# A change to a kernel

A Trainium2 kernel in raw Bass. Each change is traced through the code before it is run; then its result is given, and at the end why.

## The inputs

From the reference program:

~~~python
D_MODEL = 1024
BATCH = 1
SEQ = 512
DEPTH = 1
MEM_LEN = 256
MLA_HEADS = 8
MLA_Q_RANK = 256
MLA_KV_RANK = 128
MLA_NOPE = 64
MLA_ROPE = 32
MLA_V = 64
ROPE_THETA = 10000.0
SB_HEADS = 8
SB_HEAD_DIM = 64
X_HEADS = 4
X_HEAD_DIM = 128
D_FF = -(-8 * D_MODEL // (3 * 256)) * 256
Q_BLOCK = 128
EPS = 1e-6
SB_WIDTH = SB_HEADS * SB_HEAD_DIM
IN_SPLITS = (MLA_Q_RANK, MLA_KV_RANK, MLA_ROPE, SB_WIDTH, SB_WIDTH, SB_WIDTH, D_MODEL, D_MODEL)
D_IN = MLA_Q_RANK + MLA_KV_RANK + MLA_ROPE + 3 * SB_WIDTH + 2 * D_MODEL
kernel_name = "hybrid_mla_stickbreaking_gated_block"
_drawn_inputs = setup_inputs
def setup_inputs(seed: int = 0) -> dict:
    key = jax.random.key(seed)
    ks = jax.random.split(key, 24)
    def w(k, shape, fan_in):
        return jax.random.normal(k, shape, jnp.float32) * (fan_in ** -0.5)
    def gain(k, shape):
        return 1.0 + 0.01 * jax.random.normal(k, shape, jnp.float32)
    L = DEPTH
    return {
        "x": jax.random.normal(ks[0], (BATCH, SEQ, D_MODEL), jnp.float32),
        "mem": jax.random.normal(ks[1], (BATCH, MEM_LEN, D_MODEL), jnp.float32),
        "positions": jnp.broadcast_to(jnp.arange(SEQ, dtype=jnp.int32)[None, :], (BATCH, SEQ)),
        "g_mix": gain(ks[2], (L, D_MODEL)),
        "w_in": w(ks[3], (L, D_MODEL, D_IN), D_MODEL),
        "b_gate": 0.01 * jax.random.normal(ks[4], (L, 2, D_MODEL), jnp.float32),
        "g_q_lat": gain(ks[5], (L, MLA_Q_RANK)),
        "w_uq": w(ks[6], (L, MLA_Q_RANK, MLA_HEADS * (MLA_NOPE + MLA_ROPE)), MLA_Q_RANK),
        "g_kv_lat": gain(ks[7], (L, MLA_KV_RANK)),
        "w_ukv": w(ks[8], (L, MLA_KV_RANK, MLA_HEADS * (MLA_NOPE + MLA_V)), MLA_KV_RANK),
        "w_a_proj": w(ks[9], (L, MLA_HEADS * MLA_V, D_MODEL), MLA_HEADS * MLA_V),
        "w_b_proj": w(ks[10], (L, SB_WIDTH, D_MODEL), SB_WIDTH),
        "w_o": w(ks[11], (L, D_MODEL, D_MODEL), D_MODEL),
        "g_x": gain(ks[12], (L, D_MODEL)),
        "g_mem": gain(ks[13], (L, D_MODEL)),
        "w_xq": w(ks[14], (L, D_MODEL, X_HEADS * X_HEAD_DIM), D_MODEL),
        "w_xkv": w(ks[15], (L, D_MODEL, 2 * X_HEADS * X_HEAD_DIM), D_MODEL),
        "w_xo": w(ks[16], (L, X_HEADS * X_HEAD_DIM, D_MODEL), X_HEADS * X_HEAD_DIM),
        "g_ffn": gain(ks[17], (L, D_MODEL)),
        "w_gate": w(ks[18], (L, D_MODEL, D_FF), D_MODEL),
        "w_up": w(ks[19], (L, D_MODEL, D_FF), D_MODEL),
        "w_down": w(ks[20], (L, D_FF, D_MODEL), D_FF),
        "g_final": gain(ks[21], (D_MODEL,)),
    }
def setup_inputs(seed=0):
    import zlib
    import numpy as np
    out = dict(_drawn_inputs(seed))
    spreads = {}
    factors = {'g_mix': 8.0,
     'b_gate': 8.0,
     'g_q_lat': 8.0,
     'g_kv_lat': 8.0,
     'g_x': 8.0,
     'g_mem': 8.0,
     'g_ffn': 8.0,
     'g_final': 5.482}
    for name, (base, spread) in spreads.items():
        noise = np.random.default_rng([zlib.crc32(name.encode()), seed]).standard_normal(out[name].shape)
        drawn = base * np.exp(spread * noise) if base else spread * noise
        out[name] = __import__('jax').numpy.asarray(drawn.astype(out[name].dtype))
    for name, factor in factors.items():
        out[name] = (out[name] * factor).astype(out[name].dtype)
    return out
~~~

## The kernel

This version passes the check below. Parts that the changes do not touch are left out, as marked.

~~~python
from contextlib import ExitStack
import concourse.bass as bass
import numpy as np
from concourse import mybir
from concourse.alu_op_type import AluOpType as ALU
F32 = mybir.dt.float32
F32R = mybir.dt.float32r
I32 = mybir.dt.int32
ACT = mybir.ActivationFunctionType
AX_X = mybir.AxisListType.X
P = 128
S = 512
D = 1024
KD = D // P
MEM = 256
NH = 8
NOPE, ROPE, DV = 64, 32, 64
QK = NOPE + ROPE
QR, KVR = 256, 128
SBH, SBD = 8, 64
# ... lines 21 to 25 left out
SB_SCALE = SBD ** -0.5
# ... lines 27 to 29 left out
KB = 1024
NT = S // P
C_CQ, C_CKV, C_KR = 0, QR, QR + KVR
C_SBQ = C_KR + ROPE
C_SBK = C_SBQ + SBH * SBD
C_SBV = C_SBK + SBH * SBD
C_GA = C_SBV + SBH * SBD
U_CQ, U_SB, U_GATE, U_MERGE, U_WO, U_XV, U_XKQ, U_XO, U_FFN, U_DOWN, U_END = (
    0, 4, 16, 32, 40, 48, 52, 60, 64, 108, 132)
# ... lines 39 to 45 stand in the diff
OFF = (0, 512, 896, 1152)
CAUSAL = 1408
PT_STEP = 384
DOWN_K = (8, 8, 6)
R_MIX, R_X, R_MEM, R_FFN, R_FINAL, R_BIAS, R_Q, R_KV, R_ALL = 0, 8, 16, 24, 32, 40, 56, 58, 59
def build(nc, x, mem, positions, g_mix, w_in, b_gate, g_q_lat, w_uq, g_kv_lat, w_ukv, w_a_proj,
          w_b_proj, w_o, g_x, g_mem, w_xq, w_xkv, w_xo, g_ffn, w_gate, w_up, w_down, g_final,
          signed_freq, out):
    with ExitStack() as ctx:
# ... lines 55 to 61 left out
        h_hi = sb("h_hi", [P, KD, S], F32R, 0)
        h_lo = sb("h_lo", [P, KD, S], F32R, 16 * KB)
        xT = sb("xT", [P, KD, S], F32, 32 * KB)
# ... lines 65 to 73 left out
        rs = small("rs", S)
# ... lines 75 to 77 left out
        ident = small("ident", P)
# ... lines 79 to 82 left out
        gains = small("gains", 64)
# ... lines 84 to 91 left out
        gain_rows = area("gain_rows", [P, P], F32, 81)
# ... lines 93 to 97 left out
        wu_raw = area("wu_raw", [P, 2560], F32, 107)
# ... lines 99 to 104 left out
        q_hi = [area(f"q_hi{b}", [P, S], F32R, 32 + 4 * b) for b in range(2)]
        q_lo = [area(f"q_lo{b}", [P, S], F32R, 34 + 4 * b) for b in range(2)]
# ... lines 107 to 115 left out
        roped = area("roped", [P, S], F32, 89)
# ... lines 117 to 133 left out
        sp_hi = area("sp_hi", [P, CAUSAL], F32R, 33)
        sp_lo = area("sp_lo", [P, CAUSAL], F32R, 38.5)
        a_hi = area("a_hi", [P, CAUSAL], F32R, 44)
        a_lo = area("a_lo", [P, CAUSAL], F32R, 49.5)
# ... lines 138 to 140 left out
        ob_hi = area("ob_hi", [P, 4, S], F32R, 107)
        ob_lo = area("ob_lo", [P, 4, S], F32R, 91)
# ... lines 143 to 165 left out
        yT = area("yT", [P, 4, S], F32, 88)
        y_nat = area("y_nat", [P, NT, D], F32, 104)
        ps = [ctx.enter_context(nc.psum_tensor(f"ps{b}", [P, S], F32)) for b in range(8)]
        raw_in = [sem(f"raw_in{s}") for s in range(2)]
        hi_done = sem("hi_done")
        lo_done = sem("lo_done")
        unit_done = sem("unit_done")
# ... lines 173 to 179 stand in the diff
        x_T = sem("x_T")
        x_kept = sem("x_kept")
# ... lines 182 to 195 left out
        rope_ok, qk_hi_ok, qk_lo_ok, rope_lo_ok = map(sem, ("rope_ok", "qk_hi_ok", "qk_lo_ok", "rope_lo_ok"))
        s_mm, s_ok, e_ok, r_ok, p_ok = map(sem, ("s_mm", "s_ok", "e_ok", "r_ok", "p_ok"))
        t_mm, pt_hi_ok, pt_lo_ok = sem("t_mm"), sem("pt_hi_ok"), sem("pt_lo_ok")
        pv_mm, o_ok = sem("pv_mm"), sem("o_ok")
        pt_zero_ok, qs_zero_ok, sp_zero_ok = sem("pt_zero_ok"), sem("qs_zero_ok"), sem("sp_zero_ok")
# ... lines 201 to 204 left out
        pvb_mm, ob_hi_ok, ob_ok = sem("pvb_mm"), sem("ob_hi_ok"), sem("ob_ok")
# ... lines 206 to 216 left out
        y_ok, yT_mm, y_rs, y_left, y_right = map(sem, ("y_ok", "yT_mm", "y_rs", "y_left", "y_right"))
        def fl(ap):
            return ap.bitcast(F32)
# ... lines 220 to 227 left out
        def repeat(eng, first, n, body):
            with eng.Fori(first, first + n) as i:
                body(i)
# ... lines 231 to 237 left out
            def repeat(self, first, n, body, per):
                at = self.n
                with self.eng.Fori(first, first + n) as i:
                    self.off = (i - first) * per
                    body(i)
                assert self.n - at == per
                self.n, self.off = at + per * n, 0
        w_in_v = w_in[0].rearrange("(k p) n -> p k n", p=P)
        fills, u = [], U_SB + SB_FIRST
# ... lines 247 to 249 left out
        S_BANK, S_COL = (2, 2, 3, 7), (0, 256, 0, 0)
        P_AT = (0, 128, 384, 768)
        T_BANK, T_COL = (4, 4, 5, 6), (0, 128, 0, 0)
# ... lines 253 to 255 left out
        def _(sp):
            def load3(u, s, src, k, free=None):
                sp.wait_ge(lo_done, u - 1 if free is None else free)
                w = src.shape[2]
                sp.dma_start(raw[s][:, 0:k * w].rearrange("p (k n) -> p k n", k=k), src).then_inc(raw_in[s], 16)
            for n, (c, w) in enumerate(((C_CQ, P), (C_CQ + P, P), (C_CKV, P), (C_KR - NOPE, QK))):
# ... lines 262 to 272 stand in the diff
                for s in range(2):
                    load3(U_SB + 2 * i + s, s, cols(w_in_v, C_SBQ + 2 * P * i + P * s), KD)
            repeat(sp, 1, (U_MERGE - U_SB) // 2 - 1, in_pair)
            a_v = w_a_proj[0].rearrange("(k p) n -> p k n", p=P)
            b_v = w_b_proj[0].rearrange("(k p) n -> p k n", p=P)
            def merge(t):
                load3(U_MERGE + 2 * t, 0, cols(a_v, 2 * P * t, 2 * P), 4)
                load3(U_MERGE + 2 * t + 1, 1, cols(b_v, 2 * P * t, 2 * P), 4)
# ... lines 281 to 320 left out
        def _(pe):
# ... lines 322 to 325 left out
            def gemm(u, s, banks, kts, r_hi, r_lo, width=P, n=S, start=True, stop=True, k0=0, ready=None, free=None):
                pe.wait_ge(lo_done, u + 1)
                m = len(banks)
                for b, dst in enumerate(banks):
                    if free:
                        free(b)
                    for k in range(kts):
                        if ready and b == 0:
                            ready(k)
                        c = (k * m + b) * width
                        last = three(ps[dst][0:width, 0:n], w_hi[s][:, c:c + width], w_lo[s][:, c:c + width],
                                     r_hi[:, k0 + k, :], r_lo[:, k0 + k, :],
                                     start and k == 0, stop and k == kts - 1)
                last.then_inc(unit_done, 1)
            def statistic(n, squares):
# ... lines 341 to 348 stand in the diff
                if m >= 3:
                    pe.wait_ge(h_lo_ok, m - 2)
                for t in range(NT):
                    last = pe.transpose(ps[4 + m % 3][:, t * P:(t + 1) * P], x_nat[:, t, m * P:(m + 1) * P], ident[:, :])
                last.then_inc(x_T, 1)
            x_transposes(0)
            x_transposes(1)
            def first_units(units, k):
                for n in units:
# ... lines 358 to 360 left out
                    last = three(ps[n][0:w, :], first_hi[n][:, k * w:(k + 1) * w], first_lo[n][:, k * w:(k + 1) * w],
                                 h_hi[:, k, :], h_lo[:, k, :], k == 0, k == KD - 1)
                    if k == KD - 1:
                        last.then_inc(unit_done, 1)
            for k in range(KD):
# ... lines 366 to 369 left out
                if k >= 2:
# ... lines 371 to 389 stand in the diff
            v_lo_w = wu_lo[:, 1536:2560].rearrange("p (h d) -> p h d", h=NH)[:, :, NOPE:NOPE + DV]
            for t in range(NT):
                if t >= 2:
                    pe.wait_ge(va_lo_ok, t - 1)
                else:
                    pe.wait_ge(evac, 4)
                c = slice(t * P, (t + 1) * P)
                three(bank(2 + t % 2, NH), ckv_hi[:, c], ckv_lo[:, c], v_hi_w, v_lo_w, True, True).then_inc(va_mm, 1)
            def mla_proj(h):
                for k in range(2):
                    c = k * 768 + h * QK
                    last = three(ps[4][0:QK, :], wu_hi[:, c:c + QK], wu_lo[:, c:c + QK],
# ... lines 402 to 423 left out
            def mla_transposes(h):
# ... lines 425 to 429 left out
                for i in range(NT):
                    pe.wait_ge(p_ok, 4 * h + i + 1)
                    for j in range(i + 1):
                        c, at = T_COL[i] + j * P, P_AT[i] + j * P
                        last = pe.transpose(ps[T_BANK[i]][:, c:c + P], probs[:, at:at + P], ident[:, :])
                    if i >= 1:
                        last.then_inc(t_mm, 1)
            def pv(dst, v_hi_t, v_lo_t, h, r_hi, r_lo):
                c = slice(h // 2 * P, h // 2 * P + P)
                for j in range(NT):
                    last = three(ps[dst][:, Q0[j]:S], v_hi_t[:, j, c], v_lo_t[:, j, c], r_hi(j), r_lo(j), j == 0, j == NT - 1)
                return last
            def mla_pv(h):
                pe.wait_ge(pt_lo_ok, 4 * h + 4)
                if h == 0:
                    pe.wait_ge(pt_zero_ok, 2)
# ... lines 446 to 455 stand in the diff
                if h + 1 < NH:
# ... lines 457 to 464 stand in the diff
                for t in range(NT):
                    if t >= 2:
                        pe.wait_ge(vb_lo_ok, t - 1)
                    elif t == 0:
                        pe.wait_ge(o_ok, NH)
                    else:
                        pe.wait_ge(s_ok, 4 * NH)
                    for j in range(4):
                        last = pe.transpose(ps[6 + t % 2][:, j * P:(j + 1) * P], sbvT[:, j, t * P:(t + 1) * P], ident[:, :])
# ... lines 474 to 487 left out
            def sb_suffix(h):
                for n, j in enumerate((3, 2, 1, 0)):
                    pe.wait_ge(sp_lo_ok, 4 * h + n + 1)
                    w = S - Q0[j]
                    for part in (sp_hi, sp_lo):
                        last = pe.matmul(ps[2 + j][:, 0:w], neg_tri[:, :], part[:, OFF[j]:OFF[j] + w],
                                         start=False, stop=True, skip_group_check=True)
                        for k in range(j + 1, NT):
                            last = pe.matmul(ps[2 + j][:, Q0[k] - Q0[j]:w], neg_ones[:, :],
# ... lines 497 to 499 left out
            def sb_pv(h):
                pe.wait_ge(a_lo_ok, 4 * h + 4)
                if h >= 1:
                    pe.wait_ge(ob_ok, h)
                else:
                    pe.wait_ge(vb_lo_ok, NT)
                pv(6, vb_hi, vb_lo, h, lambda j: a_hi[:, OFF[j]:OFF[j] + S - Q0[j]],
# ... lines 507 to 517 stand in the diff
                    sb_scores(h)
                    sb_pv(h - 1)
                    filler(u)
                sb_suffix(h)
                filler(u + 1)
# ... lines 523 to 530 stand in the diff
                pe.wait_ge(evac, G_MERGE + 4 * t)
                gemm(U_MERGE + 2 * t + 1, 1, [2, 3], 4, ob_hi, ob_lo)
            repeat(pe, 1, 3, merge)
            def wo(i):
                for s in range(2):
                    pe.wait_ge(evac, G_WO - 1 + 2 * i + s)
# ... lines 537 to 541 left out
            for m in range(KD):
                for t in range(2):
                    c = m % 2 * MEM + t * P
                    last = pe.transpose(ps[4 + m // 2][:, c:c + P], mem_nat[:, t, m * P:(m + 1) * P], ident[:, :])
# ... lines 546 to 561 left out
            def x_keys(h):
                pe.wait_ge(evac, G_XKQ + 2 * h - 1)
                gemm(U_XKQ + 2 * h, 0, [0], KD, mn_hi, mn_lo, n=MEM)
# ... lines 565 to 588 left out
            def x_pv(h):
# ... lines 590 to 593 left out
                for j in range(2):
                    last = three(ps[6][:, :], xv_hi[:, j, c], xv_lo[:, j, c], xpT_hi[:, j, :], xpT_lo[:, j, :], j == 0, j == 1)
                last.then_inc(xpv_mm, 1)
            def xo_part(v, heads):
                s = v % 2
                for b in range(2):
                    for k in heads:
                        pe.wait_ge(xo_lo_ok, k + 1)
                        c = (2 * k + b) * P
                        last = three(ps[2 * s + b][:, :], w_hi[s][:, c:c + P], w_lo[s][:, c:c + P],
# ... lines 604 to 611 stand in the diff
            x_queries(1)
            x_transposes_of(0)
            x_keys(2)
# ... lines 615 to 678 left out
        def _(act):
# ... lines 680 to 686 left out
            def split_hi(u, s, n=1024, first=False):
                act.wait_ge(raw_in[s], 8 * (u - s))
                if not first:
                    act.wait_ge(unit_done, u - 1)
                act.activation(w_hi[s][:, 0:n], raw[s][:, 0:n], ACT.Copy).then_inc(hi_done, 1)
            def square(n, src):
                if n > 0 if isinstance(n, int) else True:
                    act.wait_ge(sq_added, n)
                act.activation(sq_tile[:, :].rearrange("p (a n) -> p a n", a=1), src, ACT.Square).then_inc(sq_ok, 1)
            def inv_rms(n, dst, size):
                act.preload_act_table_set("natural_log")
                act.wait_ge(stat_ok, n + 1)
                act.activation(dst, ps[7][:, :], ACT.Ln, scale=1.0 / size, bias=eps_c).then_inc(ln_ok, 1)
                act.wait_ge(ln_ok, n + 1)
                exp_and_ln()
# ... lines 702 to 710 stand in the diff
            def gained(dst, m, src, row, ok):
                act.activation(tile(dst, m), src, ACT.Copy, scale=col(gains, row + m)).then_inc(ok, 1)
            for m in range(KD):
                act.wait_ge(x_kept, m + 1)
                gained(h_hi, m, tile(xT, m), R_MIX, h_hi_ok)
                square(Q_X + m, tile(xT, m))
                if m in (1, 2):
                    split_first(m + 1)
                if m == 4:
# ... lines 720 to 730 stand in the diff
            act.activation(neg_ones[:, :], ones[:, :], ACT.Copy, scale=-1.0).then_inc(const_r, 1)
            for n in range(2):
                act.wait_ge(evac, n + 1)
                square(Q_CQ + n, tile(c_raw, n))
            act.wait_ge(evac, 3)
# ... lines 736 to 768 left out
            def mla_out(h):
                act.wait_ge(pv_mm, h + 1)
                rows = slice(h % 2 * DV, (h % 2 + 1) * DV)
                act.activation(oa[rows, h // 2, :], ps[6][rows, :], ACT.Copy).then_inc(o_ok, 1)
            def sb_stage_hi(h):
                rows = slice(h % 2 * SBD, (h % 2 + 1) * SBD)
                if h >= 2:
                    act.wait_ge(z_mm, 4 * (h - 1))
                if h % 2 == 0:
                    kb = h // 2 % 2
# ... lines 779 to 786 stand in the diff
                    act.wait_ge(s_ok, 4 * h + i + 1)
                    act.activation(p, p, ACT.Exp, bias=stat[:, i:i + 1], scale=-1.0,
                                   accum_out=stat[:, 8 + i:9 + i]).then_inc(e_ok, 1)
                act.wait_ge(r_ok, h + 1)
                act.wait_ge(e_ok, 4 * h + 4)
# ... lines 792 to 803 stand in the diff
                    sb_stage_hi(0)
                for i in range(NT):
                    act.wait_ge(t_mm, 3 * h + DONE[i])
                    if h >= 1 and i == 0:
                        act.wait_ge(pv_mm, h)
                    dst = pT[:, i * P:i * P + (i + 1) * PT_STEP].rearrange("p (j c) -> p j c", c=PT_STEP)[:, :, 0:P]
                    src = ps[T_BANK[i]][:, T_COL[i]:T_COL[i] + (i + 1) * P].rearrange("p (a n) -> p a n", a=i + 1)
                    act.activation(dst, src, ACT.Copy).then_inc(pt_hi_ok, 1)
            def softplus(h):
                for n, j in enumerate((3, 2, 1, 0)):
# ... lines 814 to 818 left out
                    steps.link(act.activation(st, ps[2 + j][:, d0:d0 + S - j * P], ACT.Abs))
# ... lines 820 to 826 stand in the diff
            for t in range(NT):
                act.wait_ge(vT_mm, t + 1)
                act.activation(vb_hi[:, t, :], ps[6 + t % 2][:, :], ACT.Copy).then_inc(vb_hi_ok, 1)
            def sb_out(h):
                act.wait_ge(pvb_mm, h + 1)
                rows = slice(h % 2 * SBD, (h % 2 + 1) * SBD)
# ... lines 833 to 870 left out
            act.wait_ge(mem_in, 16)
            for t in range(2):
                if t:
                    act.wait_ge(mem_sq, 1)
# ... lines 875 to 894 stand in the diff
            exp_and_ln()
            act.activation(stat_x[:, 4:6], stat_x[:, 4:6], ACT.Exp, scale=-0.5).then_inc(mem_rs, 1)
            def wo(i, first=False):
# ... lines 898 to 917 left out
            def x_keys(h):
                split_hi(U_XKQ + 2 * h + 1, 1)
                act.wait_ge(unit_done, U_XKQ + 2 * h + 1)
                act.activation(xk_hi[:, h, :], ps[0][:, 0:MEM], ACT.Copy).then_inc(xk_hi_ok, 1)
# ... lines 922 to 945 left out
            for h in range(XH):
# ... lines 947 to 950 left out
                if h + 2 < XH:
                    x_keys(h + 2)
                elif h + 2 == XH:
# ... lines 954 to 965 stand in the diff
                    m = 2 * i + b
                    if not (head and b == 0):
                        split_hi(U_FFN + 2 * m + 1, 1)
                    split_hi(U_FFN + 2 * m + 2, 0)
                    act.wait_ge(evac, G_FFN + 2 * m + 1)
# ... lines 971 to 976 left out
            for i in range(2):
                for k in range(4):
                    for j in range(3):
                        c = 3 * k + j + 1
                        if c < 12 or i == 0:
                            split_hi(U_DOWN + 12 * i + c, c % 2, P * DOWN_K[c % 3])
# ... lines 983 to 989 stand in the diff
                        act.activation(y_nat[:, t, 0:S], ps[2 + t][:, :], ACT.Copy).then_inc(y_ok, 1)
            act.wait_ge(stat_ok, N_X4 + 1)
            act.activation(stat[:, 0:4], ps[7][:, 0:4], ACT.Sqrt, scale=1.0 / D, bias=eps_c).then_inc(rs_ok, 1)
# ... lines 993 to 997 left out
        def _(pool):
# ... lines 999 to 1034 left out
            add_squares(Q_X, KD, 1, N_X)
            add_squares(Q_CQ, 2, 2, N_CQ)
# ... lines 1037 to 1062 stand in the diff
            add_squares(Q_X3, KD, 4, N_X3)
            add_squares(Q_X4, KD - 1, 5, N_X4)
        @block.vector
        def _(dve):
            steps = Steps(dve, dve_step)
            def split_lo(u, s, n=1024):
                dve.wait_ge(hi_done, u + 1)
                dve.tensor_tensor(w_lo[s][:, 0:n], raw[s][:, 0:n], fl(w_hi[s][:, 0:n]), ALU.subtract).then_inc(lo_done, 1)
# ... lines 1071 to 1082 left out
            def reduce_angles(unit):
                steps.link(dve.tensor_scalar(turns[r, :], ang[r, :], 1.0 / (2 * np.pi * unit), magic, ALU.mult, ALU.add))
                steps.link(dve.tensor_scalar(turns[r, :], turns[r, :], magic, unit, ALU.subtract, ALU.mult))
                for c in (c1, c2, c3):
                    steps.link(dve.scalar_tensor_tensor(out=ang[r, :], in0=turns[r, :], scalar=-c, in1=ang[r, :],
                                                        op0=ALU.mult, op1=ALU.add))
            dve.wait_ge(pos_in, 16)
            dve.wait_ge(freq_in, 16)
# ... lines 1091 to 1097 stand in the diff
                dve.wait_ge(x_T, m + 1)
                dve.tensor_copy(tile(xT, m), bank(4 + m % 3)).then_inc(x_kept, 1)
            x_keep(0)
            for m in range(KD):
# ... lines 1102 to 1108 left out
                if m == 5:
                    dve.wait_ge(wu_hi_ok, 1)
                    dve.tensor_tensor(wu_lo[:, :], wu_raw[:, :], fl(wu_hi[:, :]), ALU.subtract).then_inc(wu_lo_ok, 1)
            split_lo(4, 0)
            reduce_angles(1.0)
            pi32 = 3.1415925
# ... lines 1115 to 1120 stand in the diff
                    split_lo(5, 1)
                dve.wait_ge(unit_done, n + 1)
                dve.tensor_tensor(c_raw[:, n, :], ps[n][:, :], rs[:, :], ALU.mult).then_inc(evac, 1)
            dve.wait_ge(unit_done, 4)
            dve.tensor_tensor(c_raw[r, 3, :], ps[3][r, :], rs[r, :], ALU.mult).then_inc(evac, 1)
            dve.wait_ge(evac, 4)
# ... lines 1127 to 1129 left out
            steps.link(dve.tensor_tensor(swapped[r, :], swapped[r, :], sin_t[r, :], ALU.mult))
            steps.link(dve.tensor_tensor(roped[r, :], c_raw[r, 3, :], cos_t[r, :], ALU.mult))
            dve.tensor_tensor(roped[r, :], roped[r, :], swapped[r, :], ALU.add).then_inc(kr_ok, 1)
            def sb_epilogue(u):
# ... lines 1134 to 1140 stand in the diff
                dve.tensor_tensor(gates[:, u - U_GATE, :], ps[u % 2][:, :], rs[:, :], ALU.mult).then_inc(evac, 1)
            split_lo(6, 0)
            for n in range(3):
                row, which = (R_Q, R_Q + 1, R_KV)[n], (0, 0, 1)[n]
# ... lines 1145 to 1147 left out
            for n in range(3):
                dst, hi = ((cq_lo, cq_hi) if n < 2 else (ckv_lo, ckv_hi))
                dst, hi = (dst[:, n, :], hi[:, n, :]) if n < 2 else (dst[:, :], hi[:, :])
                dve.wait_ge(c_hi_ok, n + 1)
                dve.tensor_tensor(dst, c_norm[:, n, :], fl(hi), ALU.subtract).then_inc(c_lo_ok, 1)
            for b in range(2):
                dve.wait_ge(kr_hi_ok, b + 1)
# ... lines 1155 to 1164 stand in the diff
                dve.wait_ge(proj_mm, 2 * h + 1)
                if h >= 1:
                    dve.wait_ge(rope_lo_ok, h)
                else:
                    dve.wait_ge(kr_lo_ok, 2)
                dve.wait_ge(qk_hi_ok, 3 * h + 1)
                dve.stream_shuffle(swapped[r, :], ps[4][r, :], swap).then_inc(dve_rope, 1)
                dve.tensor_tensor(roped[r, :], ps[4][r, :], cos_t[r, :], ALU.mult).then_inc(dve_rope, 1)
# ... lines 1173 to 1178 stand in the diff
                if h % 2 == 0:
                    kb = h // 2 % 2
                    n += 1
                    dve.wait_ge(sq_stage_hi, n)
                    dve.tensor_tensor(ks_lo[kb][:, :], sbk[:, h // 2, :], fl(ks_hi[kb][:, :]), ALU.subtract).then_inc(sq_stage_lo, 1)
# ... lines 1184 to 1198 left out
            def sb_out_lo(h):
                rows = slice(h % 2 * SBD, (h % 2 + 1) * SBD)
                dve.wait_ge(ob_hi_ok, h + 1)
                dve.tensor_tensor(ob_lo[rows, h // 2, :], ps[6][rows, :], fl(ob_hi[rows, h // 2, :]), ALU.subtract).then_inc(ob_ok, 1)
            dve.wait_ge(pool_const, 6)
# ... lines 1204 to 1209 stand in the diff
                dve.memset(pT[:, base + 3 * PT_STEP + 256:base + 3 * PT_STEP + 384].bitcast(mybir.dt.uint32), 0).then_inc(pt_zero_ok, 1)
            for h in range(NH):
                for i in range(NT):
                    w = (i + 1) * P
                    dve.wait_ge(s_mm, 3 * h + DONE[i])
                    if h >= 1 and i == 0:
                        dve.wait_ge(t_mm, 3 * h)
                    dve.tensor_tensor_reduce(out=probs[:, P_AT[i]:P_AT[i] + w], in0=ps[S_BANK[i]][:, S_COL[i]:S_COL[i] + w],
                                             in1=mask_row[:, S - w:S], scale=-MLA_SCALE, scalar=3.0e38,
                                             op0=ALU.add, op1=ALU.min, accum_out=stat[:, i:i + 1]).then_inc(s_ok, 1)
                dve.wait_ge(e_ok, 4 * h + 4)
# ... lines 1221 to 1231 stand in the diff
                    hi = pT[:, v].rearrange("p (j c) -> p j c", c=PT_STEP)[:, :, 0:P]
                    lo = pT[:, 1664 + v.start:1664 + v.stop].rearrange("p (j c) -> p j c", c=PT_STEP)[:, :, 0:P]
                    src = ps[T_BANK[i]][:, T_COL[i]:T_COL[i] + (i + 1) * P].rearrange("p (a n) -> p a n", a=i + 1)
# ... lines 1235 to 1243 stand in the diff
            for t in range(NT):
                dve.wait_ge(vb_hi_ok, t + 1)
                dve.tensor_tensor(vb_lo[:, t, :], ps[6 + t % 2][:, :], fl(vb_hi[:, t, :]), ALU.subtract).then_inc(vb_lo_ok, 1)
            for h in range(SBH):
# ... lines 1248 to 1266 left out
                for n, j in enumerate((3, 2, 1, 0)):
# ... lines 1268 to 1270 left out
                    dve.tensor_tensor(a_lo[:, d:d + w], stick[:, S_AT[j]:S_AT[j] + w], fl(a_hi[:, d:d + w]), ALU.subtract).then_inc(a_lo_ok, 1)
                u = U_GATE + 2 * h + 1
                split_lo(u + 1, (u + 1) % 2)
# ... lines 1274 to 1301 stand in the diff
            def wo(i, first=False):
                for s in range(2):
                    m = 2 * i + s
                    if not (first and s == 0):
                        split_lo(U_WO + m + 1, (s + 1) % 2)
                    dve.wait_ge(unit_done, U_WO + m + 1)
# ... lines 1308 to 1322 left out
            def x_keys(h):
                split_lo(U_XKQ + 2 * h + 1, 1)
                dve.wait_ge(xk_hi_ok, h + 1)
                dve.tensor_tensor(xk_lo[:, h, :], ps[0][:, 0:MEM], fl(xk_hi[:, h, :]), ALU.subtract).then_inc(evac, 1)
# ... lines 1327 to 1348 left out
            for h in range(XH):
# ... lines 1350 to 1352 left out
                for j in range(2):
                    dve.wait_ge(xt_hi_ok, 2 * h + j + 1)
                    dve.tensor_tensor(xpT_lo[:, j, :], ps[4 + j][:, :], fl(xpT_hi[:, j, :]), ALU.subtract).then_inc(xt_lo_ok, 1)
                if h + 2 < XH:
                    x_keys(h + 2)
                elif h + 2 == XH:
                    split_lo(U_XO + 1, 1)
# ... lines 1360 to 1371 stand in the diff
                    m = 2 * i + b
                    if not (head and b == 0):
                        split_lo(U_FFN + 2 * m + 1, 1)
# ... lines 1375 to 1390 left out
            for i in range(2):
                for k in range(4):
                    for j in range(3):
                        c = 3 * k + j + 1
                        if c < 12 or i == 0:
# ... lines 1396 to 1401 stand in the diff
            for t in range(NT):
                dve.tensor_scalar(y_nat[:, t, 0:S], y_nat[:, t, 0:S], stat[:, 4 + t:5 + t], None, ALU.mult).then_inc(y_left, 1)
_INS = ["x", "mem", "positions", "g_mix", "w_in", "b_gate", "g_q_lat", "w_uq", "g_kv_lat", "w_ukv", "w_a_proj",
        "w_b_proj", "w_o", "g_x", "g_mem", "w_xq", "w_xkv", "w_xo", "g_ffn", "w_gate", "w_up", "w_down", "g_final"]
# ... lines 1406 to 1419 left out
~~~

## The check

Each version is built for the chip and then run in the instruction-level simulator with its race detector on. The run must end, and the outputs must be finite and agree with the reference within bounds. A version can fail by a data race, a semaphore race, a deadlock, NaN or inf, wrong values, a read of memory that it has not written, or a refusal by the build. The simulator fills memory that was never written with NaN and refuses most reads of bytes that still belong to an earlier tile.

## Change 1, to the kernel above

~~~diff
--- before.py
+++ after.py
@@ -39,7 +39,7 @@
 G_CQ, G_SB, G_GATE, G_MERGE, G_WO, G_XKQ, G_XO, G_FFN, G_DOWN, G_END = (
     0, 4, 16, 32, 48, 56, 64, 72, 116, 124)
 SB_FIRST = 3
-SB_FILL = (1, 1, 1, 1, 1, 1, 1, 2)
+SB_FILL = (2, 1, 1, 1, 1, 1, 1, 1)
 Q_X, Q_CQ, Q_X2, Q_X3, Q_X4 = 0, 8, 10, 18, 26
 N_X, N_CQ, N_CKV, N_X2, N_X3, N_X4 = 0, 1, 2, 3, 4, 5
 Q0 = (0, 128, 256, 256)
@@ -173,7 +173,7 @@
         evac = sem("evac")
         more_in = [sem(f"more_in{n}") for n in range(2)]
         x_in = [sem(f"x_in{t}") for t in range(NT)]
-        gains_in, pos_in, wu_in, mem_in, y_out = map(sem, ("gains_in", "pos_in", "wu_in", "mem_in", "y_out"))
+        gain_mix_in, gains_in, pos_in, wu_in, mem_in, y_out = map(sem, ("gain_mix_in", "gains_in", "pos_in", "wu_in", "mem_in", "y_out"))
         pool_const = sem("pool_const")
         const_r = sem("const_r")
         gains_T, gains_ok = sem("gains_T"), sem("gains_ok")
@@ -262,11 +262,14 @@
                 dst = (raw + raw_more)[n][:, 0:KD * w].rearrange("p (k n) -> p k n", k=KD)
                 sp.dma_start(dst, cols(w_in_v, c, w)).then_inc((raw_in + more_in)[n], 16)
                 if n == 0:
-                    rows = ((g_mix[0], R_MIX, 8), (g_x[0], R_X, 8), (g_mem[0], R_MEM, 8), (g_ffn[0], R_FFN, 8),
-                            (g_final, R_FINAL, 8), (b_gate[0].rearrange("a n -> (a n)"), R_BIAS, 16),
-                            (g_q_lat[0], R_Q, 2), (g_kv_lat[0], R_KV, 1))
-                    for src, row, count in rows:
-                        sp.dma_start(gain_rows[row:row + count, :], src.rearrange("(k p) -> k p", p=P)).then_inc(gains_in, 16)
+                    sp.dma_start(gain_rows[0:8, :], g_mix[0].rearrange("(k p) -> k p", p=P)).then_inc(gain_mix_in, 16)
+            rows = ((g_x[0], R_X, 8), (g_mem[0], R_MEM, 8), (g_ffn[0], R_FFN, 8), (g_final, R_FINAL, 8),
+                    (b_gate[0].rearrange("a n -> (a n)"), R_BIAS, 16), (g_q_lat[0], R_Q, 2), (g_kv_lat[0], R_KV, 1))
+            for src, row, count in rows:
+                sp.dma_start(gain_rows[row:row + count, :], src.rearrange("(k p) -> k p", p=P)).then_inc(gains_in, 16)
+            sp.dma_start(wu_raw[:, 0:1536].rearrange("p (k n) -> p k n", k=2),
+                         w_uq[0].rearrange("(k p) n -> p k n", p=P)).then_inc(wu_in, 16)
+            sp.dma_start(wu_raw[:, 1536:2560], w_ukv[0]).then_inc(wu_in, 16)
             for s in range(2):
                 load3(U_SB + s, s, cols(w_in_v, C_SBQ + P * s), KD, free=s + 1)
             def in_pair(i):
@@ -341,8 +344,8 @@
                 pe.wait_ge(sq_added, squares)
                 pe.matmul(ps[7][:, :], ones[:, :], sq_sum[:, :], start=True, stop=True).then_inc(stat_ok, 1)
             pe.wait_ge(pool_const, 4)
-            pe.wait_ge(gains_in, 16 * 8)
-            pe.transpose(ps[7][:, 0:R_ALL], gain_rows[0:R_ALL, :], ident[0:R_ALL, 0:R_ALL]).then_inc(gains_T, 1)
+            pe.wait_ge(gain_mix_in, 16)
+            pe.transpose(ps[7][:, 0:8], gain_rows[0:8, :], ident[0:8, 0:8]).then_inc(gains_T, 1)
             for t in range(NT):
                 pe.wait_ge(x_in[t], 16)
             def x_transposes(m):
@@ -371,19 +374,22 @@
                     first_units((2, 3), k - 2)
             pe.wait_ge(gains_ok, 1)
             statistic(N_X, Q_CQ)
+            pe.wait_ge(gains_in, 16 * 7)
+            pe.transpose(ps[6][:, 0:R_ALL], gain_rows[0:R_ALL, :], ident[0:R_ALL, 0:R_ALL]).then_inc(gains_T, 1)
             first_units((2, 3), KD - 2)
             first_units((2, 3), KD - 1)
-            def filler(u):
-                pe.wait_ge(evac, u - 1)
-                gemm(u, u % 2, [u % 2], KD, h_hi, h_lo)
-            filler(4)
+            def filler(u, b=None, read_out=None):
+                pe.wait_ge(evac, u - 1 if read_out is None else read_out)
+                gemm(u, u % 2, [u % 2 if b is None else b], KD, h_hi, h_lo)
+            pe.wait_ge(x_kept, KD)
+            gemm(4, 0, [4], KD, h_hi, h_lo)
             pe.wait_ge(rs_ok, 1)
             statistic(N_CQ, Q_X2)
             pe.wait_ge(sq_kv_ok, 1)
-            pe.wait_ge(x_kept, KD)
+            pe.wait_ge(gains_ok, 2)
             pe.matmul(ps[6][:, :], ones[:, :], sq_kv[:, :], start=True, stop=True).then_inc(stat_ok, 1)
-            filler(5)
-            filler(6)
+            gemm(5, 1, [5], KD, h_hi, h_lo)
+            filler(6, read_out=1)
             pe.wait_ge(wu_lo_ok, 1)
             pe.wait_ge(c_lo_ok, 3)
             v_hi_w = wu_hi[:, 1536:2560].rearrange("p (h d) -> p h d", h=NH)[:, :, NOPE:NOPE + DV]
@@ -446,10 +452,10 @@
                 pv(6, va_hi, va_lo, h, lambda j: pT[:, j * PT_STEP + Q0[j]:j * PT_STEP + S],
                    lambda j: pT[:, 1664 + j * PT_STEP + Q0[j]:1664 + j * PT_STEP + S]).then_inc(pv_mm, 1)
             pe.wait_ge(c_lo_ok, 3)
+            pe.wait_ge(evac, 6)
             mla_proj(0)
+            filler(7, read_out=2)
             for h in range(NH):
-                if h == 0:
-                    filler(fills[0][0])
                 mla_scores(h)
                 if h >= 1:
                     mla_pv(h - 1)
@@ -457,8 +463,7 @@
                     if h == 0:
                         pe.wait_ge(qk_lo_ok, 2)
                     mla_proj(h + 1)
-                if h >= 1:
-                    filler(fills[h][0])
+                filler(fills[h][-1])
                 mla_transposes(h)
             def v_transposes():
                 pe.wait_ge(evac, G_GATE)
@@ -507,11 +512,10 @@
                    lambda j: a_lo[:, OFF[j]:OFF[j] + S - Q0[j]]).then_inc(pvb_mm, 1)
             pe.wait_ge(qs_zero_ok, 1)
             sb_scores(0)
-            filler(fills[NH - 1][1])
+            filler(U_GATE)
             mla_pv(NH - 1)
-            filler(U_GATE)
             v_transposes()
-            pe.wait_ge(sp_zero_ok, 1)
+            pe.wait_ge(sp_zero_ok, 2)
             for h in range(SBH):
                 u = U_GATE + 2 * h
                 if h >= 1:
@@ -523,8 +527,7 @@
             pe.wait_ge(oa_lo_ok, 2)
             gemm(U_MERGE, 0, [0, 1], 4, oa_hi, oa_lo, free=lambda b: pe.wait_ge(evac, G_MERGE - 1 + b))
             sb_pv(SBH - 1)
-            pe.wait_ge(ob_ok, SBH)
-            gemm(U_MERGE + 1, 1, [2, 3], 4, ob_hi, ob_lo)
+            gemm(U_MERGE + 1, 1, [2, 3], 4, ob_hi, ob_lo, ready=lambda k: pe.wait_ge(ob_ok, 2 * k + 2))
             def merge(t):
                 pe.wait_ge(evac, G_MERGE + 4 * t - 2)
                 gemm(U_MERGE + 2 * t, 0, [0, 1], 4, oa_hi, oa_lo)
@@ -604,8 +607,8 @@
                                      xo_hi[:, k, :], xo_lo[:, k, :], k == 0, k == XH - 1)
                     if heads[-1] == XH - 1:
                         last.then_inc((xo_mm, unit_done)[b], 1)
+            x_keys(0)
             pe.wait_ge(h_lo_ok, 2 * KD)
-            x_keys(0)
             x_queries(0)
             x_keys(1)
             x_scores(0)
@@ -702,9 +705,6 @@
                 act.activation(dst, dst, ACT.Exp, scale=-0.5).then_inc(rs_ok, 1)
             for t in range(NT):
                 act.dma_start(x_nat[:, t, :], x[0, t * P:(t + 1) * P, :]).then_inc(x_in[t], 16)
-            act.dma_start(wu_raw[:, 0:1536].rearrange("p (k n) -> p k n", k=2),
-                          w_uq[0].rearrange("(k p) n -> p k n", p=P)).then_inc(wu_in, 16)
-            act.dma_start(wu_raw[:, 1536:2560], w_ukv[0]).then_inc(wu_in, 16)
             split_first(0)
             split_first(1)
             act.wait_ge(gains_ok, 1)
@@ -720,11 +720,11 @@
                     act.wait_ge(wu_in, 32)
                     act.activation(wu_hi[:, :], wu_raw[:, :], ACT.Copy).then_inc(wu_hi_ok, 1)
             split_hi(4, 0, first=True)
+            inv_rms(N_X, rs[:, :], D)
             act.wait_ge(trig_arg, 1)
             r = slice(NOPE, QK)
             act.activation(sin_t[r, :], ang[r, :], ACT.Sin).then_inc(trig_ok, 1)
             act.activation(cos_t[r, :], turns[r, :], ACT.Sin, bias=half_pi_c[r, :]).then_inc(trig_ok, 1)
-            inv_rms(N_X, rs[:, :], D)
             split_hi(5, 1, first=True)
             act.wait_ge(pool_const, 4)
             act.activation(neg_tri[:, :], scratch[:, :], ACT.Copy).then_inc(const_r, 1)
@@ -779,8 +779,8 @@
                     act.activation(ks_hi[kb][:, :], sbk[:, h // 2, :], ACT.Copy).then_inc(sq_stage_hi, 1)
                 act.activation(qs_hi[h % 2][rows, :], sbq[rows, h // 2, :], ACT.Copy).then_inc(sq_stage_hi, 1)
             stage_hi(0)
+            split_hi(8, 0)
             stage_rope_hi(0)
-            split_hi(8, 0)
             for h in range(NH):
                 for i in range(NT):
                     p = probs[:, P_AT[i]:P_AT[i] + (i + 1) * P]
@@ -792,12 +792,11 @@
                 for i in range(NT):
                     p = probs[:, P_AT[i]:P_AT[i] + (i + 1) * P]
                     act.activation(p, p, ACT.Copy, scale=stat[:, 12 + i:13 + i]).then_inc(p_ok, 1)
-                if h >= 1:
-                    mla_out(h - 1)
                 if h + 1 < NH:
                     stage_hi(h + 1)
                 if h >= 1:
-                    split_hi(fills[h][0] + 1, (fills[h][0] + 1) % 2)
+                    mla_out(h - 1)
+                split_hi(fills[h][-1] + 1, (fills[h][-1] + 1) % 2)
                 if h + 1 < NH:
                     stage_rope_hi(h + 1)
                 else:
@@ -820,7 +819,6 @@
                     steps.link(act.activation(st, st, ACT.Exp, scale=-1.0))
                     act.activation(st, st, ACT.Ln, bias=one_c).then_inc(l_ok, 1)
             S_AT = (0, 512, 896, 1152)
-            split_hi(U_GATE, 0)
             softplus(0)
             split_hi(U_GATE + 1, 1)
             mla_out(NH - 1)
@@ -875,20 +873,17 @@
                 act.activation(mem_junk[:, :], mem_nat[:, t, :], ACT.Square, accum_out=stat_x[:, 4 + t:5 + t]).then_inc(mem_sq, 1)
             sb_out(SBH - 1)
             act.wait_ge(evac, G_MERGE)
-            def merge(t, first=False):
-                if not first:
-                    split_hi(U_MERGE + 2 * t + 1, 1)
+            def merge(t):
                 for part in range(2):
                     for b in range(2):
                         g = tile(gates, 8 * part + 2 * t + b)
                         act.activation(g, g, ACT.Sigmoid, bias=col(gains, R_BIAS + 8 * part + 2 * t + b)).then_inc(sig_ok, 1)
-                split_hi(U_MERGE + 2 * t + 2, 0)
+                for s in range(2):
+                    split_hi(U_MERGE + 2 * t + 2 + s, s)
                 for b in range(2):
                     act.wait_ge(m_ok, 2 * t + b + 1)
                     act.activation(tile(m_hi, 2 * t + b), tile(gates, 2 * t + b), ACT.Copy).then_inc(m_hi_ok, 1)
-            merge(0, first=True)
-            repeat(act, 1, 3, merge)
-            split_hi(U_WO + 1, 1)
+            repeat(act, 0, 4, merge)
             act.preload_act_table_set("natural_log")
             act.wait_ge(mem_sq, 2)
             steps.link(act.activation(stat_x[:, 4:6], stat_x[:, 4:6], ACT.Ln, scale=1.0 / D, bias=eps_c))
@@ -954,12 +949,15 @@
                     split_hi(U_XO + 1, 1)
                 x_out(h)
             for v in range(4):
-                split_hi(U_XO + v + 2, v % 2)
+                if v == 0:
+                    split_hi(U_XO + 2, 0)
                 for b in range(2):
                     m = 2 * v + b
                     act.wait_ge(evac, G_XO + m + 1)
                     gained(h_hi, m, tile(xT, m), R_FFN, h_hi_ok)
                     square(Q_X3 + m, tile(xT, m))
+                if v >= 1:
+                    split_hi(U_XO + v + 2, v % 2)
             inv_rms(N_X3, rs[:, :], D)
             def ffn(i, head=False):
                 for b in range(2):
@@ -983,7 +981,8 @@
                     m = 4 * i + k
                     act.wait_ge(evac, G_DOWN + m + 1)
                     square(Q_X4 + m, tile(xT, m))
-                    act.activation(yT[:, k, :], xT[:, m, :], ACT.Copy, scale=gains[:, R_FINAL + m:R_FINAL + m + 1]).then_inc(y_ok, 1)
+                    if m + 1 < KD:
+                        act.activation(yT[:, k, :], xT[:, m, :], ACT.Copy, scale=gains[:, R_FINAL + m:R_FINAL + m + 1]).then_inc(y_ok, 1)
                 if i == 0:
                     act.wait_ge(yT_mm, 1)
                     for t in range(NT):
@@ -1037,26 +1036,25 @@
             for h in range(NH):
                 pool.wait_ge(dve_rope, 2 * h + 2)
                 if h:
-                    pool.wait_ge(rope_lo_ok, h)
+                    pool.wait_ge(rope_ok, h)
                 else:
                     pool.wait_ge(sum_clear, 3)
                 r = slice(NOPE, QK)
                 steps.link(pool.tensor_tensor(swapped[r, :], swapped[r, :], sin_t[r, :], ALU.mult))
                 pool.tensor_tensor(roped[r, :], roped[r, :], swapped[r, :], ALU.add).then_inc(rope_ok, 1)
-                pool.wait_ge(rope_ok, h + 1)
-                pool.wait_ge(qk_hi_ok, 3 * h + 3)
-                pool.tensor_tensor(q_lo[h % 2][r, :], roped[r, :], fl(q_hi[h % 2][r, :]), ALU.subtract).then_inc(rope_lo_ok, 1)
-            pool.wait_ge(rope_lo_ok, NH)
+            pool.wait_ge(rope_ok, NH)
             pool.wait_ge(proj_mm, 2 * NH)
             for b in range(2):
                 other = slice((1 - b) * SBD, (2 - b) * SBD)
                 pool.memset(qs_hi[b][other, :].bitcast(mybir.dt.uint32), 0)
                 last = pool.memset(qs_lo[b][other, :].bitcast(mybir.dt.uint32), 0)
             last.then_inc(qs_zero_ok, 1)
-            pool.wait_ge(pv_mm, NH)
-            for part in (sp_hi, sp_lo, a_hi, a_lo):
-                last = pool.memset(part[:, OFF[3]:OFF[3] + P].bitcast(mybir.dt.uint32), 0)
-            last.then_inc(sp_zero_ok, 1)
+            for parts, used, count, own in (((sp_hi, sp_lo), s_mm, 3 * NH, qs_zero_ok), ((a_hi, a_lo), pv_mm, NH, sp_zero_ok)):
+                pool.wait_ge(used, count)
+                pool.wait_ge(own, 1)
+                for part in parts:
+                    last = pool.memset(part[:, OFF[3]:OFF[3] + P].bitcast(mybir.dt.uint32), 0)
+                last.then_inc(sp_zero_ok, 1)
             pool.wait_ge(z_mm, 4 * SBH)
             pool.dma_start(mem_nat[:, :, :], mem[0].rearrange("(t p) d -> p t d", p=P)).then_inc(mem_in, 16)
             add_squares(Q_X2, KD, 3, N_X2)
@@ -1091,7 +1089,7 @@
             steps.link(dve.tensor_copy(turns[r, :], pos_i[r, :]))
             steps.link(dve.tensor_scalar(ang[r, :], turns[r, :], consts[r, 3:4], None, ALU.mult))
             dve.wait_ge(gains_T, 1)
-            dve.tensor_copy(gains[:, 0:R_ALL], ps[7][:, 0:R_ALL]).then_inc(gains_ok, 1)
+            dve.tensor_copy(gains[:, 0:8], ps[7][:, 0:8]).then_inc(gains_ok, 1)
             split_first(0)
             split_first(1)
             def x_keep(m):
@@ -1115,6 +1113,8 @@
             steps.link(dve.tensor_scalar(ang[r, :], ang[r, :], pi32, -pi32, ALU.min, ALU.max))
             dve.scalar_tensor_tensor(out=turns[r, :], in0=ang[r, :], scalar=-1.0, in1=ang[r, :], op0=ALU.mult,
                                      op1=ALU.min).then_inc(trig_arg, 1)
+            dve.wait_ge(gains_T, 2)
+            dve.tensor_copy(gains[:, 8:R_ALL], ps[6][:, 8:R_ALL]).then_inc(gains_ok, 1)
             dve.wait_ge(rs_ok, 1)
             for n in range(3):
                 if n == 2:
@@ -1134,7 +1134,8 @@
                 n = u - U_SB
                 dve.wait_ge(unit_done, u + 1)
                 dst = (sbq, sbk, sbvT)[n // 4][:, n % 4, :]
-                dve.scalar_tensor_tensor(out=dst, in0=ps[u % 2][:, :], scalar=SB_SCALE if n < 4 else 1.0,
+                b = u if u in (4, 5) else u % 2
+                dve.scalar_tensor_tensor(out=dst, in0=ps[b][:, :], scalar=SB_SCALE if n < 4 else 1.0,
                                          in1=rs[:, :], op0=ALU.mult, op1=ALU.mult).then_inc(evac, 1)
             def gate_epilogue(u):
                 dve.wait_ge(unit_done, u + 1)
@@ -1155,10 +1156,10 @@
                 dve.tensor_tensor(k_lo[b][r, :], roped[r, :], fl(k_hi[b][r, :]), ALU.subtract).then_inc(kr_lo_ok, 1)
             dve.wait_ge(sq_kv_ok, 1)
             sb_epilogue(4)
+            sb_epilogue(5)
             for t in range(NT):
                 dve.wait_ge(va_hi_ok, t + 1)
                 dve.tensor_tensor(va_lo[:, t, :], ps[2 + t % 2][:, :], fl(va_hi[:, t, :]), ALU.subtract).then_inc(va_lo_ok, 1)
-            sb_epilogue(5)
             split_lo(7, 1)
             def stage_lo(h):
                 b = h % 2
@@ -1173,6 +1174,9 @@
                 dve.tensor_tensor(q_lo[b][0:NOPE, :], ps[4][0:NOPE, :], fl(q_hi[b][0:NOPE, :]), ALU.subtract).then_inc(qk_lo_ok, 1)
                 dve.wait_ge(qk_hi_ok, 3 * h + 2)
                 dve.tensor_tensor(k_lo[b][0:NOPE, :], ps[5][0:NOPE, :], fl(k_hi[b][0:NOPE, :]), ALU.subtract).then_inc(qk_lo_ok, 1)
+            def stage_rope_lo(h):
+                dve.wait_ge(qk_hi_ok, 3 * h + 3)
+                dve.tensor_tensor(q_lo[h % 2][r, :], roped[r, :], fl(q_hi[h % 2][r, :]), ALU.subtract).then_inc(rope_lo_ok, 1)
             def sb_stage_lo(h):
                 rows = slice(h % 2 * SBD, (h % 2 + 1) * SBD)
                 n = h + (h + 1) // 2
@@ -1204,6 +1208,8 @@
             stage_lo(0)
             split_lo(8, 0)
             sb_epilogue(6)
+            stage_rope_lo(0)
+            sb_epilogue(7)
             dve.wait_ge(const_r, 2)
             dve.wait_ge(c_hi_ok, 3)
             for base in (0, 1664):
@@ -1221,11 +1227,12 @@
                 dve.reciprocal(stat[:, 12:16], stat[:, 8:12]).then_inc(r_ok, 1)
                 if h + 1 < NH:
                     stage_lo(h + 1)
-                u = fills[h][0]
-                if h >= 1:
-                    split_lo(u + 1, (u + 1) % 2)
+                u = fills[h][-1]
+                split_lo(u + 1, (u + 1) % 2)
                 if h + 1 == NH:
                     sb_stage_lo(0)
+                else:
+                    stage_rope_lo(h + 1)
                 for i in range(NT):
                     dve.wait_ge(pt_hi_ok, 4 * h + max(i + 1, 2))
                     v = slice(i * P, i * P + (i + 1) * PT_STEP)
@@ -1235,9 +1242,7 @@
                     dve.tensor_tensor(lo, src, fl(hi), ALU.subtract).then_inc(pt_lo_ok, 1)
                 sb_epilogue(u)
             sb_mask(0)
-            split_lo(U_GATE, 0)
             sb_softplus(0)
-            sb_epilogue(fills[NH - 1][1])
             split_lo(U_GATE + 1, 1)
             dve.wait_ge(o_ok, NH)
             gate_epilogue(U_GATE)
@@ -1274,28 +1279,23 @@
                 gate_epilogue(u)
             split_lo(U_MERGE + 1, 1)
             sb_out_lo(SBH - 1)
-            def merge(t, first=False):
-                if not first:
-                    split_lo(U_MERGE + 2 * t + 1, 1)
+            def merge(t):
                 for part in range(2):
-                    if part == 1:
-                        split_lo(U_MERGE + 2 * t + 2, 0)
                     dve.wait_ge(unit_done, U_MERGE + 2 * t + 1 + part)
                     dve.wait_ge(sig_ok, 4 * t + 2 + 2 * part)
                     for b in range(2):
                         g = tile(gates, 8 * part + 2 * t + b)
                         dve.tensor_tensor(g, bank(2 * part + b), g, ALU.mult).then_inc(evac, 1)
+                    split_lo(U_MERGE + 2 * t + 2 + part, part)
                 for b in range(2):
                     dve.wait_ge(evac, G_MERGE + 4 * t + 3 + b)
                     dve.tensor_tensor(tile(gates, 2 * t + b), tile(gates, 2 * t + b), tile(gates, 8 + 2 * t + b), ALU.add).then_inc(m_ok, 1)
                 for b in range(2):
                     dve.wait_ge(m_hi_ok, 2 * t + b + 1)
                     dve.tensor_tensor(tile(m_lo, 2 * t + b), tile(gates, 2 * t + b), fl(tile(m_hi, 2 * t + b)), ALU.subtract).then_inc(m_lo_ok, 1)
-            merge(0, first=True)
-            repeat(dve, 1, 3, merge)
+            repeat(dve, 0, 4, merge)
             def residual(m, b):
                 dve.tensor_tensor(tile(xT, m), bank(b), tile(xT, m), ALU.add).then_inc(evac, 1)
-            split_lo(U_WO + 1, 1)
             dve.wait_ge(mem_rs, 1)
             for t in range(2):
                 dve.tensor_scalar(mem_nat[:, t, :], mem_nat[:, t, :], stat_x[:, 4 + t:5 + t], None, ALU.mult).then_inc(mem_n, 1)
@@ -1360,12 +1360,14 @@
                 dve.wait_ge(xo_hi_ok, h + 1)
                 dve.tensor_tensor(xo_lo[:, h, :], ps[6][:, :], fl(xo_hi[:, h, :]), ALU.subtract).then_inc(xo_lo_ok, 1)
             for v in range(4):
-                split_lo(U_XO + v + 2, v % 2)
+                if v == 0:
+                    split_lo(U_XO + 2, 0)
                 for b in range(2):
                     dve.wait_ge((xo_mm, unit_done)[b], (v + 1, U_XO + v + 1)[b])
                     residual(2 * v + b, 2 * (v % 2) + b)
-                for b in range(2):
                     gained_lo(2 * v + b, R_FFN, 2 * KD + 2 * v + b + 1)
+                if v >= 1:
+                    split_lo(U_XO + v + 2, v % 2)
             dve.wait_ge(rs_ok, N_X3 + 1)
             def ffn(i, head=False):
                 for b in range(2):
@@ -1396,6 +1398,8 @@
                             split_lo(U_DOWN + 12 * i + c, c % 2, P * DOWN_K[c % 3])
                     dve.wait_ge(unit_done, U_DOWN + 12 * i + 3 * k + 3)
                     residual(4 * i + k, k % 2)
+            dve.wait_ge(evac, G_END)
+            dve.tensor_scalar(yT[:, 3, :], xT[:, KD - 1, :], gains[:, R_FINAL + KD - 1:R_FINAL + KD], None, ALU.mult).then_inc(y_ok, 1)
             dve.wait_ge(rs_ok, N_X4 + 1)
             dve.reciprocal(stat[:, 4:8], stat[:, 0:4]).then_inc(y_rs, 1)
             dve.wait_ge(y_rs, 1)
~~~

### Trace

**Step 1. Hunks in order.**
1. `SB_FILL` becomes (2,1,…,1); feeds `fills`.
2. New semaphore `gain_mix_in`.
3. SP: `g_mix` rows on `gain_mix_in`, seven loads on `gains_in`; `wu_raw` loads move from ACT.
4. PE: first transpose covers rows 0:8 into `ps[7]`.
5. PE: second gains transpose into `ps[6]`; units 4, 5 into banks 4, 5; `read_out`.
6. PE MLA: `evac` 6, `filler(7)`, `fills[h][-1]`.
7. PE: `filler(U_GATE)` before `mla_pv(7)`; `sp_zero_ok` 2; `ready` on `ob_ok`; `x_keys(0)` before `h_lo_ok`.
8. ACT: `inv_rms` before Sin; splits reordered; `mla_out` moved; merge, XO and last `yT` reworked.
9. Pool: rope `q_lo` removed; memsets in two groups.
10. DVE: two gains copies, epilogue banks, `stage_rope_lo`, merge, XO, last `yT`.

**Step 2. Gains.** Seven loads give `16 * 7`, the wait used. Rows 0:59 are all loaded before the second transpose. Is `ps[6]` free? `x_transposes` uses bank `4 + m % 3`, so m = 2 and 5 land in `ps[6]`, read by `x_keep(5)`. The transpose follows `statistic(N_X, Q_CQ)`, which waits `sq_added` 8; each square follows `act.wait_ge(x_kept, m + 1)`, so `x_kept` is 8. The copy out waits `gains_T` 2, and the `sq_kv` matmul overwriting `ps[6]` waits `gains_ok` 2. `gains[:, 0:8]` and `gains[:, 8:59]` are disjoint. DVE readers of `R_Q` come after `dve.wait_ge(evac, 4)`, whose fourth increment sits on a DVE instruction behind the copy.

**Step 3. Deadlock in the prologue?** DVE waits `gains_T` 2 after `trig_arg`. PE needs `sq_added` and `gains_in`, which come from ACT's loop, Pool and SP, and `lo_done`, `h_lo_ok` and `gains_ok` 1, which DVE raises before this wait. ACT's `inv_rms` needs `stat_ok` 1 from PE, then `trig_arg` from DVE, which depends on no later ACT work. The `wu_in` wait of 32 still matches two DMAs, now on SP. No cycle forms.

**Step 4. Units 4 to 7 and `evac`.** DVE order: c_raw gives 1 to 4, epilogue u gives u + 1.
- Unit 4 in `ps[4]`: last reader `x_keep(6)`, covered by `x_kept` 8. Unit 5 in `ps[5]` likewise (m = 7).
- Unit 6 in `ps[0]` waits `evac` 1, the read of `ps[0]`.
- `mla_proj(0)` writes `ps[4]`, `ps[5]` after `evac` 6, both epilogues.
- Unit 7 in `ps[1]` waits 2.
- Unit 8 waits 7, the epilogue of unit 6.

`sb_epilogue(5)` before the va loop needs `unit_done` 6; unit 5 precedes the va matmuls on PE, and `split_lo(5, 1)` is earlier. Every bank has its closing wait.

**Step 5. `fills`.** The building lines are left out. From `u = U_SB + SB_FIRST` = 7 and nine units: `fills[0]` = (7, 8), `fills[7]` = (15), ending at `U_GATE` = 16. PE runs 7, then 8…15, then 16. ACT and DVE split 8, then 9…16, then 17. Epilogues 7, 8…15 run once each. `split_hi(8, 0)` needs `unit_done` 7, unit 6, earlier on PE. At h = 0, `split_hi(9, 1)` needs unit 7, issued before the scores. At h = 7, `split_hi(16, 0)` needs `unit_done` 15, unit 14 at h = 6. `filler(16)` waits `evac` 15 and `lo_done` 17, both produced in the loop. Counts agree.

**Step 6. Rope.** `stage_rope_lo(h)` waits `qk_hi_ok` 3h + 3, the increment of the ACT rope copy; its body is left out, so its wait on `rope_ok` is not visible. DVE overwrites `roped` in `stage_lo(h + 1)` after `wait_ge(rope_lo_ok, h + 1)`, now a wait on its own earlier subtract. Pool waits `dve_rope` and its own `rope_ok`. At h = 0, DVE `stage_lo(1)` needs `qk_hi_ok` 4 and 5 from `stage_hi(1)`, before ACT's split; `stage_rope_hi(1)` needs Pool, which needs only `dve_rope` 4. The order is live.

**Step 7. `mla_out` after `stage_hi`.** `mla_transposes(h)` (bank 6 at i = 3) and then `mla_pv(h)` overwrite `ps[6]` later; the former's first waits are in left-out lines, and the latter's `pt_lo_ok` 4h + 4 follows ACT copies issued after `mla_out(h - 1)`. Only the ACT order shifts.

**Step 8. Memsets.** `sp_hi` at area 33 and `sp_lo` at 38.5, `OFF[3]` = 1152 columns = 4.5 KiB, cover 37.5 to 38 and 43 to 43.5. `q_hi[1]` spans 36 to 38. Its last reader is `mla_scores(7)`, covered by `s_mm` 24, and the writers precede those scores. What lies at 43 is in left-out lines; the K tiles of line 107 onward would be read last by `mla_scores` of some head, covered by `s_mm` 24 too. If `qs_*` alias there, the declaration is not visible. `a_hi`, `a_lo` still wait `pv_mm` 8, and the second group waits `sp_zero_ok` 1 first, so the increments are ordered; PE waits 2.

**Step 9. Merge.** `ready(k)` waits `ob_ok` 2, 4, 6, 8 for `ob[:, k, :]`, holding heads 2k and 2k + 1; `sb_pv(7)` writes `ps[6]`, not banks 2, 3. ACT at t splits 34 + 2t and 35 + 2t; t = 3 gives 40, 41, replacing `U_WO + 1`. `split_hi(35, 1)` needs unit 33, which needs `ob_ok` 8 from earlier DVE work. DVE `split_lo(35)` needs `hi_done` 36, which ACT gives before waiting `m_ok`. At t = 0: PE unit 34 waits `evac` 34, unit 35 waits 36. Live and counted.

**Step 10. `x_keys(0)` ahead of `h_lo_ok`.** It is `gemm(U_XKQ, 0, [0], KD, mn_hi, mn_lo)` after `wait_ge(evac, G_XKQ - 1)` = 55. The WO residuals give 49 to 56; `ps[0]` for even m is last read at m = 6, `evac` 55, if WO uses banks 0, 1. The operands are `mn`, not `h`, so the moved wait guarded only `x_queries`. The waits on `mn` sit in lines 546 to 561, left out.

**Step 11. XO.** Units 60 to 63. Splits: 62 at v = 0 start, 63 after v = 1, 64 after v = 2, 65 after v = 3. `split_hi(63, 1)` needs `unit_done` 62; PE unit 63 needs `lo_done` 64, and DVE's v = 1 residuals need only unit 61. DVE `gained_lo` for b = 0 needs ACT, which waits `evac` G_XO + m + 1, the residual just issued. `gained_lo` now directly follows the residual writing `xT[m]`. Its body is left out; its count argument `2 * KD + m + 1` matches `h_hi_ok`, which follows the `evac` wait. `xo_part` incrementing `xo_mm` after bank b = 0 does not need `gained_lo`. No cycle.

**Step 12. Last `yT`.** DVE writes `yT[:, 3, :]` after `wait_ge(evac, G_END)` = 124, its own last residual. The earlier content (m = 3) was read by the transposes signalled on `yT_mm` 1; ACT waits that before splitting the later down units, which lead through `unit_done` 132 to DVE. `y_ok` totals: 4 + 4 + 3 from ACT, 1 from DVE, still 12. Can DVE's increment pass ACT's eleventh? DVE waits `unit_done`, `evac` and, in `split_lo`, `hi_done`. ACT at m = 6 waits `evac` 123, squares, increments `y_ok` 11. At k = 3, i = 1, ACT splits c = 10, 11 (units 130, 131) after that increment, and unit 131 gates the last residual. So DVE's increment is the twelfth, provided ACT's completions follow its queue; the Trainium skill, PSUM — Partial Sum Buffer, calls the ScalarE queue strict FIFO. A fp32 pointer scalar in SBUF is legal on DVE.

**Step 13. Forecast.** No printed line yields a certain fault. The riskiest accesses are the early `sp_hi`/`sp_lo` memsets, closed by `pool.wait_ge(used, count)` with `s_mm` 24, and the two-engine `y_ok`, ordered through the split of unit 131. A race in left-out aliasing remains possible. The version is expected to pass.

Verdict before the run: it passes the check (chance of passing: 66 in 100).

### Result

The version passed the check.

## Why change 1 passed

A near version failed with a data race:

~~~text
RaceCondition: Serialization hazard (Pool instruction with Q7 core 0 writing SBUF partitions 64-79 then Pool instruction with Q7 core 4 writing SBUF partitions 64-79): the earlier instruction is Pool instruction #51 and engine Pool is only synchronized with Pool instructions through #49 when the current instruction issues; two Q7 cores both reading, or both writing, the same 16 SBUF partitions at the same time can corrupt data and hang the Pool engine (seen on trn2 hardware). Make the Pool engine wait for the earlier instruction's completion before it issues the current one.
Earlier instruction:
[cut]
~~~

From that version to this one:

~~~diff
--- before.py
+++ after.py
@@ -1050,6 +1050,7 @@
                 last = pool.memset(qs_lo[b][other, :].bitcast(mybir.dt.uint32), 0)
             last.then_inc(qs_zero_ok, 1)
-            for parts, used, count in (((sp_hi, sp_lo), s_mm, 3 * NH), ((a_hi, a_lo), pv_mm, NH)):
+            for parts, used, count, own in (((sp_hi, sp_lo), s_mm, 3 * NH, qs_zero_ok), ((a_hi, a_lo), pv_mm, NH, sp_zero_ok)):
                 pool.wait_ge(used, count)
+                pool.wait_ge(own, 1)
                 for part in parts:
                     last = pool.memset(part[:, OFF[3]:OFF[3] + P].bitcast(mybir.dt.uint32), 0)
~~~

The riskiest place is the Pool tail, where the memsets were split into groups that can start early. The message states the rule: two Q7 cores both writing the same 16 SBUF partitions at once can corrupt data and hang Pool, so Pool must wait for the earlier instruction's completion. The Trainium skill, GPSIMD Engine Reference, also says consecutive Pool instructions are no barrier between cores.

For b = 0, `other` is partitions 64 to 127. Counted from that start, core 0 writes 64-79. The memsets of `part[:, OFF[3]:OFF[3] + P]` start at partition 0, so core 4 writes 64-79. This matches the message. Among the printed Pool lines, the pair that fits is a b = 0 `qs` memset and the `sp_hi` memset; the bytes need not overlap.

In the near version only `pool.wait_ge(used, count)` on `s_mm` 24 lay between them, which orders PE's scores, not Pool's memsets. `pool.wait_ge(own, 1)` on `qs_zero_ok` closes it, because the last `qs` memset raises that semaphore on completion.

The original kernel was protected by `pool.wait_ge(pv_mm, NH)`: `mla_pv(NH - 1)` follows `pe.wait_ge(qs_zero_ok, 1)` on PE. The second group keeps that wait and adds `sp_zero_ok` 1. Nothing was run on a chip.

The trace in hindsight. The trace picked the right place but missed the cause. Steps 8 and 13 closed the early `sp_hi`/`sp_lo` memsets with `s_mm` 24 alone; the near version had that wait and raced. The deciding line, `pool.wait_ge(own, 1)` on `qs_zero_ok`, was never named; step 8 read `own` only for the second group, as increment ordering.

Step 12: "`y_ok` totals: 4 + 4 + 3 from ACT, 1 from DVE, still 12" is true. At i = 0 ACT gives 1 to 8; at i = 1, increments 9 to 11 come from ACT and 12 from DVE, so the count itself holds for the printed lines; only left-out lines could add more.

Steps 5, 6, 7, 8, 10 and 11 rested on left-out lines. The pass settles them, including aliasing, for the simulator only.

To carry over. When a wait ahead of a Pool compute instruction is replaced by an earlier one, check whether the old wait also ordered it behind earlier Pool writes with a different start partition. Where two Q7 cores would both write the same 16 SBUF partitions, such writes need a wait that covers the earlier one's completion (on Pool's own completion semaphore, or on one that follows it, as `pv_mm` did here) or an explicit drain, even when their bytes are disjoint.
